# A change to a kernel

A Trainium2 kernel in Tile for eight cores. Each change is traced through the code before it is run; then its result is given, and at the end why.

## The inputs

From the reference program:

~~~python
D_MODEL = 1024
BATCH = 1
SEQ = 2048
DEPTH = 1
G_GROUPS = 8
G_WIDTH = 512
G_HEAD = G_WIDTH // G_GROUPS
CHUNK = 128
R_WIDTH = 512
R_HEAD = 64
R_HEADS = R_WIDTH // R_HEAD
DECAY_LORA = 32
AAA_LORA = 32
GATE_LORA = 96
D_FF = 4 * D_MODEL
ALPHA = (2.0 * DEPTH) ** 0.25
BETA = (8.0 * DEPTH) ** -0.25
LN_EPS = 1e-5
GN_EPS = 64e-5
R_SHIFT_COLS = 3 * R_WIDTH + DECAY_LORA + AAA_LORA + GATE_LORA
IN_COLS = 2 * G_WIDTH + R_SHIFT_COLS + 2 * D_MODEL
kernel_name = 'hybrid_gmlp_rwkv7_deepnorm_adaln'
_first_inputs = setup_float32
~~~

The reference program's inputs, by name, type and shape, before any split over the cores:

~~~text
x: bfloat16 [1, 2048, 1024]
c: bfloat16 [1, 1024]
w_ada: bfloat16 [1, 1024, 6144]
b_ada: bfloat16 [1, 6144]
w_in: bfloat16 [1, 1024, 4768]
b_in: bfloat16 [1, 4768]
g_ln_v: bfloat16 [1, 512]
b_ln_v: bfloat16 [1, 512]
w_spatial: bfloat16 [1, 8, 128, 128]
b_spatial: bfloat16 [1, 8, 128]
mu_shift: bfloat16 [1, 1696]
w0: bfloat16 [1, 512]
w_decay_up: bfloat16 [1, 32, 512]
a0: bfloat16 [1, 512]
w_aaa_up: bfloat16 [1, 32, 512]
w_gate_up: bfloat16 [1, 96, 512]
k_k: bfloat16 [1, 512]
k_a: bfloat16 [1, 512]
r_k: bfloat16 [1, 8, 64]
gn_gain: bfloat16 [1, 512]
gn_bias: bfloat16 [1, 512]
w_branch_a: bfloat16 [1, 512, 1024]
w_branch_b: bfloat16 [1, 512, 1024]
w_out: bfloat16 [1, 1024, 1024]
b_out: bfloat16 [1, 1024]
ln1_g: bfloat16 [1, 1024]
ln1_b: bfloat16 [1, 1024]
w_ff1: bfloat16 [1, 1024, 4096]
b_ff1: bfloat16 [1, 4096]
w_ff2: bfloat16 [1, 4096, 1024]
b_ff2: bfloat16 [1, 1024]
ln2_g: bfloat16 [1, 1024]
ln2_b: bfloat16 [1, 1024]
~~~

## The kernel

This version passes the check below. Parts that the changes do not touch are left out, as marked.

~~~python
import numpy as np
import concourse.bass as bass
import concourse.tile as tile
from concourse import mybir
from concourse.libnrt import PhysicalAddress
from concourse.replica_groups import get_dma_mask_from_physical, logical_to_physical_core_id
BF = mybir.dt.bfloat16
F32 = mybir.dt.float32
I32 = mybir.dt.int32
ALU = mybir.AluOpType
AF = mybir.ActivationFunctionType
AX = mybir.AxisListType
P = 128
D = 1024
TOK = 256
HALO = TOK + 1
KD = D // P
ALPHA = 2.0 ** 0.25
LN_EPS = 1e-5
GN_EPS = 64e-5
EM05 = float(np.exp(-0.5))
LAM = 40
GROUPS = [list(range(8))]
C_ID, C_MU, C_MK, C_MD, C_MO, C_BLK, C_CEN, C_HS, C_N = 0, 128, 256, 512, 640, 768, 896, 1024, 1536
def input_shard_spec():
    return {}
# ... lines 27 to 45 left out
def kernel(tc, ins, outs):
    nc = tc.nc
    PE, ACT, DVE, POOL, SP = nc.tensor, nc.scalar, nc.vector, nc.gpsimd, nc.sync
    out = outs[0]
    W = {k: v for k, v in ins.items()}
    from contextlib import ExitStack
    with ExitStack() as st:
        cpool = st.enter_context(tc.sbuf_pool(name="consts", bufs=1))
# ... lines 54 to 58 left out
        psum = st.enter_context(tc.psum_pool(name="psum", bufs=1))
        def mmps(shape=(P, 512), dt=F32, name="mm"):
            return psum.tile(list(shape), dt, name=name, tag="mm", bufs=2)
        def chps(shape=(P, 512), dt=F32, name="ch"):
            return psum.tile(list(shape), dt, name=name, tag="ch", bufs=4)
        def mk_alloc(pool):
            def alloc(shape, dt, name, tag=None, bufs=None):
                kw = {}
                if tag:
                    kw["tag"] = tag
                if bufs:
                    kw["bufs"] = bufs
                return pool.tile(list(shape), dt, name=name, **kw)
            return alloc
        A, B, C = mk_alloc(apool), mk_alloc(s1pool), mk_alloc(s2pool)
        con = cpool.tile([P, C_N], BF, name="con")
# ... lines 75 to 78 left out
        onef = cpool.tile([P, 8], F32, name="onef")
        DVE.memset(onef[:], 1.0)
        twos = cpool.tile([1, P], BF, name="twos")
        DVE.memset(twos[:], 2.0)
        ones = cpool.tile([1, P], BF, name="ones")
        DVE.memset(ones[:], 1.0)
        zrow = cpool.tile([P, 512], BF, name="zrow")
# ... lines 86 to 89 left out
        c_sb = cpool.tile([8, P], BF, name="c_sb")
        ACT.dma_start(out=c_sb[:], in_=W["c"].rearrange("o (k p) -> (o k) p", p=P))
        warm = cpool.tile([1, 8], F32, name="warm")
        ACT.activation(warm[:], onef[0:1, :], AF.Tanh)
        pid_a = ACT.partition_id()
        bada1 = cpool.tile([1, 256], BF, name="bada1")
# ... lines 96 to 101 left out
        id8 = cpool.tile([8, 8], BF, name="id8")
# ... lines 103 to 109 left out
        x_sb = apool.tile([P, 2, D], BF, name="x_sb")
# ... lines 111 to 114 left out
        wlora = cpool.tile([P, KD, 160], BF, name="wlora")
# ... lines 116 to 118 left out
        prows = [cpool.tile([P, P], BF, name=f"prow{i}") for i in range(2)]
# ... lines 120 to 123 left out
        def prm(eng, g, name, ap, n, width=P):
            pidx[name] = g * P + nrow[g]
            eng.dma_start(out=prows[g][nrow[g]:nrow[g] + n, 0:width], in_=ap)
            nrow[g] += n
        def rows(ap):
            return ap.rearrange("o (n p) -> (o n) p", p=P)
# ... lines 130 to 140 left out
        wgu = cpool.tile([96, 512], BF, name="wgu")
        def wcols(ap, c0):
            return ap[:, :, c0:c0 + 512]
        wo = W["w_out"].rearrange("o (k p) n -> p (o k) n", p=P)
# ... lines 145 to 166 left out
        wt = {}
        wdma = []
        NBUF = 5
        def load_next():
            i = len(wt)
            if i >= len(wlist):
                return
            key, tag, src = wlist[i]
            t = wpool.tile([P, src.shape[1], src.shape[2]], BF, name=f"w{i}", tag=tag, bufs=3 if tag == "w" else 2)
            if i == 0:
                DVE.tensor_copy(t[0:1, 0, 0:1], mrow[:, 0:1])
            if 0 < i < 3:
                with tc.issue_after(wdma[-1].ins):
                    wdma.append(SP.dma_start(out=t[:], in_=src))
            else:
                wdma.append(SP.dma_start(out=t[:], in_=src))
            wt[key] = t
        wup = cpool.tile([64, 512], BF, name="wup")
        SP.dma_start(out=wup[0:32, :], in_=W["w_decay_up"].rearrange("o k n -> (o k) n"))
        SP.dma_start(out=wup[32:64, :], in_=W["w_aaa_up"].rearrange("o k n -> (o k) n"))
        bada2 = cpool.tile([1, 512], BF, name="bada2")
        SP.dma_start(out=bada2[:], in_=W["b_ada"][:, bass.ds(pid_sp * 512 + 2048, 512)])
        neghalf = cpool.tile([P, 2], F32, name="neghalf")
        DVE.memset(neghalf[:], -0.5)
        lamb = cpool.tile([P, 1], F32, name="lamb")
        DVE.memset(lamb[:], -LAM * float(np.log(2.0)))
        flags = cpool.tile([P, 8], F32, name="flags")
        DVE.memset(flags[:], 1.0)
        DVE.memset(flags[:, 0:1], 0.0)
        flag = cpool.tile([P, 1], F32, name="flag")
# ... lines 197 to 199 left out
        def warm_pe(n, after):
            w = chps((P, 512), F32, "wrm")
            for _ in range(n):
                with tc.issue_after(after.ins):
                    PE.matmul(w[:], zrow[:, 0:P], zrow[:], start=True, stop=True)
        warm_pe(2, cps_ins)
        cth = cpool.tile([P, 8], F32, name="cth")
        cth_ins = ACT.activation(cth[:], cps[:], AF.Tanh, scale=0.5)
        cat = cpool.tile([P, 8], F32, name="cat")
        DVE.scalar_tensor_tensor(cat[:], cth[:], 1.0, cps[:], ALU.add, ALU.mult)
        cact = cpool.tile([P, 8], BF, name="cact")
# ... lines 211 to 214 left out
        mrow = cpool.tile([1, 256], BF, name="mrow")
# ... lines 216 to 218 left out
        with tc.issue_after(wdma[2].ins):
            def bcast_row(eng, ap, n, name):
                t = cpool.tile([P, n], BF, name=name)
                eng.dma_start(out=t[:], in_=ap.broadcast_to([P, n]))
                return t
            bo2 = cpool.tile([1, 1, D], BF, name="bo2")
# ... lines 225 to 228 left out
            bsp = cpool.tile([8, P], BF, name="bsp")
            SP.dma_start(out=bsp[:], in_=W["b_spatial"].rearrange("o g t -> (o g) t"))
            b_vg = cpool.tile([1, 512], BF, name="b_vg")
# ... lines 232 to 250 left out
        hx = cpool.tile([P, KD], F32, name="hx")
# ... lines 252 to 265 left out
        sh1 = cpool.tile([P, KD], F32, name="sh1")
        DVE.tensor_copy(sh1[:], mcp[:, 0:8])
        sc1 = cpool.tile([P, KD], F32, name="sc1")
        DVE.tensor_scalar(sc1[:], mcp[:, 8:16], 1.0, None, ALU.add)
        pc = cpool.tile([P, 2, P], F32, name="pc")
        def prm_cols(g):
            pps = mmps((P, P), BF, f"pps{g}")
            PE.transpose(pps[:], prows[g][:], ident)
            DVE.tensor_copy(pc[:, g, :], pps[:])
        def cols(name, n, i=0, rows_=slice(0, P)):
            j = pidx[name] + i
            return pc[rows_, j // P, j % P:j % P + n]
        def col(name, i=0, rows_=slice(0, P)):
            return cols(name, 1, i, rows_)
        hT = apool.tile([P, KD, HALO + 1], BF, name="hT")
        hh = cpool.tile([P, KD], F32, name="hh")
# ... lines 282 to 284 left out
        for k in range(KD):
            if k % 2:
                ACT.activation(hT[:, k, 1:HALO], xT[:, k, :], AF.Identity, bias=sh1[:, k:k + 1], scale=sc1[:, k:k + 1])
            else:
                DVE.tensor_scalar(hT[:, k, 1:HALO], xT[:, k, :], sc1[:, k:k + 1], sh1[:, k:k + 1], ALU.mult, ALU.add)
        ommu = cpool.tile([P, 14], F32, name="ommu")
        nid = cpool.tile([14, 14], BF, name="nid")
        nfl = cpool.tile([P, 1], F32, name="nfl")
        DVE.tensor_scalar(nfl[:], flag[:], 1.0, None, ALU.subtract)
        prm_cols(0)
        for a, bb, n, o in (("mu_rkv", "b_rkv", 12, 0), ("mu_l1", "b_l1", 2, 12)):
            DVE.tensor_scalar(ommu[:, o:o + n], cols(a, n), -1.0, 1.0, ALU.mult, ALU.add)
        DVE.tensor_scalar(nid[:], ident[0:14, 0:14], nfl[0:14, :], None, ALU.mult)
        w0h = cpool.tile([P, 4], F32, name="w0h")
        DVE.tensor_scalar(w0h[:], cols("w0", 4), 0.5, None, ALU.mult)
        a0h = cpool.tile([P, 4], F32, name="a0h")
        DVE.tensor_scalar(a0h[:], cols("a0", 4), 0.5, None, ALU.mult)
        kah = cpool.tile([P, 4], F32, name="kah")
        DVE.tensor_scalar(kah[:], cols("k_a", 4), 0.5, None, ALU.mult)
        kam = cpool.tile([P, 4], F32, name="kam")
        DVE.tensor_scalar(kam[:], cols("k_a", 4), -0.5, 1.0, ALU.mult, ALU.add)
        zk = C([P, 4, TOK], BF, "zk", tag="d4", bufs=4)
        zr = A([P, 4, TOK], BF, "zr", tag="zr")
# ... lines 308 to 312 left out
        def shifted(lhs, m, pj, wj, dst, alloc=chps):
            ps = alloc((P, HALO), F32, "zps")
            oj = (pj - pidx["b_rkv"]) if pj < pidx["b_rkv"] + 12 else 12 + pj - pidx["b_l1"]
            for k in range(KD):
                lastmm = PE.matmul(ps[0:m, :], lhs(k), hT[:, k, 0:HALO], start=(k == 0), stop=(k == KD - 1))
                if k == 5:
                    PE.matmul(ps[0:m, 0:1], prows[0][0:14, 0:m], nid[:, oj:oj + 1], start=False, stop=False)
# ... lines 320 to 322 left out
            ACT.activation(
                t1[rr, :], ps[rr, 0:TOK], AF.Identity, bias=pc[rr, 0, pj:pj + 1], scale=pc[rr, 0, wj:wj + 1]
            )
            DVE.scalar_tensor_tensor(
                dst, ps[rr, 1:HALO], ommu[rr, oj:oj + 1], t1[rr, :], ALU.mult, ALU.add
            )
        shifted(lambda k: wlora[:, k, 0:64], 64, pidx["b_l1"], pidx["mu_l1"], zl[0:64, :])
        for t in range(4):
            shifted(lambda k: wt["K"][:, k, t * P:(t + 1) * P], P, pidx["b_rkv"] + 4 + t, pidx["mu_rkv"] + 4 + t, zk[:, t, :])
        load_next()
        kks = C([P, 4, TOK], BF, "kks", tag="BG", bufs=4)
        for t in range(4):
            DVE.tensor_scalar(kks[:, t, :], zk[:, t, :], col("k_k", t), None, ALU.mult)
        sq = C([P, 4, TOK], BF, "sq", tag="KG", bufs=4)
        for t in range(4):
            POOL.tensor_tensor(sq[:, t, :], kks[:, t, :], kks[:, t, :], ALU.mult)
        def rsqrt(src, n, op, val, scale, name):
            x = B([P, n], F32, name + "x", tag="rqx")
            if op == "max":
                DVE.tensor_scalar(x[:], src, val, None, ALU.max)
            else:
                DVE.tensor_scalar(x[:], src, scale, val, ALU.mult, ALU.add)
            xm = B([P, n], F32, name + "m", tag="rqm")
            DVE.tensor_scalar(xm[:], x[:], -0.5, None, ALU.mult)
            s = B([P, n], I32, name + "s", tag="rqs")
            DVE.tensor_scalar(s[:], x[:].bitcast(I32), 1, None, ALU.arith_shift_right)
            y = B([P, n], I32, name + "y", tag="rqy")
            DVE.tensor_scalar(y[:], s[:], -1.0, float(0x5F3759DF), ALU.mult, ALU.add)
# ... lines 351 to 360 left out
        thx = zl[0:32, :]
        ACT.activation(thx, zl[0:32, :], AF.Tanh)
        thi = B([32, TOK], BF, "thi", tag="thi")
        DVE.tensor_copy(thi[:], thx)
# ... lines 365 to 367 left out
        f8 = B([P, 2, 1040], F32, "f8", tag="f8")
        ssp = mmps((P, 16), F32, "ssp")
        for c in range(2):
            for t in range(4):
# ... lines 372 to 380 left out
        for t in range(4):
            ps = mmps((P, TOK), F32, "dps")
            PE.matmul(ps[:], wup[0:32, t * P:(t + 1) * P], thi[:], start=True, stop=False)
            PE.matmul(ps[:], wup[0:32, t * P:(t + 1) * P], tlo[:], start=False, stop=True)
            ACT.activation(thd[:, t, :], ps[:], AF.Tanh, bias=w0h[:, t:t + 1], scale=0.5)
            ps = mmps((P, TOK), F32, "aps")
            PE.matmul(ps[:], wup[32:64, t * P:(t + 1) * P], zx[32:64, :], start=True, stop=True)
            ACT.activation(tha[:, t, :], ps[:], AF.Tanh, bias=a0h[:, t:t + 1], scale=0.5)
        d0 = C([P, 8, 130], BF, "d0", tag="BG", bufs=4)
        POOL.memset(d0[:], 1.0)
# ... lines 391 to 403 left out
        for h in range(2):
# ... lines 405 to 407 left out
            ACT.activation(E1[:, u], cm[:, u], AF.Exp)
            ACT.activation(E2[:, u], cm[:, u], AF.Exp, bias=lamb[:], scale=-1.0)
            e0_ins = ACT.activation(E0[:, u], cs[:, u], AF.Exp)
        with tc.issue_after(e0_ins.ins):
            ACT.activation(warm[:], onef[0:1, :], AF.Gelu_apprx_tanh)
        eL = B([P, 8], BF, "eL", tag="eL")
        DVE.tensor_scalar(eL[:], E1[:, :, 129:130].squeeze(2), float(2 ** LAM), None, ALU.mult)
        rtp = mmps((8, TOK), BF, "rtp")
        for c in range(2):
            PE.transpose(rtp[:, c * P:(c + 1) * P], rnb[:, c * 8:c * 8 + 8], ident)
# ... lines 418 to 420 left out
        for tt in range(2):
            ps = mmps((P, 2, TOK), F32, "rbp")
            for j in range(2):
                t = 2 * tt + j
# ... lines 425 to 430 left out
        for t in range(4):
            shifted(lambda k: wt["R"][:, k, t * P:(t + 1) * P], P, pidx["b_rkv"] + t, pidx["mu_rkv"] + t, zr[:, t, :])
        mps2 = chps((1, 512), F32, "mps2")
        for k in range(KD):
            with tc.issue_after(marks[-1].ins):
                PE.matmul(mps2[:], cact[:, k:k + 1], wt["ADA2"][:, k, :], start=(k == 0), stop=(k == KD - 1))
        load_next()
        mrow2 = cpool.tile([1, 512], BF, name="mrow2")
        DVE.tensor_tensor(mrow2[:], mps2[:], bada2[:], ALU.add)
        mall2 = A([1, 8, 512], BF, "mall2", tag="thg")
        with tc.collective(replica_groups=GROUPS, shared_outs=[mall2[:]], sems=1) as cc:
            (recv3,) = cc.sems
            inc = cc.remote_dma_broadcast_einops(mall2[:], mrow2[:], remote_sem=recv3, repeat="R p f -> S p R f")
            cc.wait_inc(recv3, inc, acquire=[mall2[:]])
        load_next()
        prm_cols(1)
        rkm = cpool.tile([P, 4, P], BF, name="rkm")
        for t in range(4):
            ACT.activation(rkm[:, t, :], con[:, C_BLK:C_BLK + 128], AF.Copy, scale=col("r_k", t))
        v4 = lambda a: a[:].rearrange("p t (c s) -> p t c s", c=2)
        e4 = lambda a, o: a[:].rearrange("p (t c) s -> p t c s", c=2)[:, :, :, o:o + 128]
        SI = B([P, 8, 1024], BF, "SI", tag="SI")
        AR = SI[:, 0:2, :].rearrange("p x (t c a s) -> p (x t) c a s", t=2, c=2, a=2)
        BS, KS, AT, RT, BH, KH = [SI[:, 2 + i, :].rearrange("p (t c s) -> p t c s", t=4, c=2) for i in range(6)]
# ... lines 455 to 475 left out
        ytile = [psum.tile([P, 4, 2, 64], F32, name=f"ybank{c}", tag=f"y{c}", bufs=1) for c in range(2)]
        for c in range(2):
            with tc.issue_after(e0_ins.ins):
                PE.matmul(ytile[c][:].rearrange("s t p d -> s (t p d)"), ones[:], zrow[0:1, :], start=True, stop=False)
        GT, MT, LAST = [], [], []
        m0 = C([P, 4, 64], BF, "m0", tag="m0")
# ... lines 482 to 484 left out
        def prods(pairs):
            ps = chps((P, 4, P), F32, "prod")
            for q in range(4):
                lh, rh = pairs(q)
                PE.matmul(ps[:, q, :], lh, rh, start=True, stop=True)
            return ps
        def evac(eng, dst, ps, add=None):
            if add is not None:
                DVE.tensor_tensor(dst, ps[:], add, ALU.add)
            elif eng is ACT:
                ACT.copy(dst, ps[:])
            else:
                DVE.tensor_copy(dst, ps[:])
        def run_pair(*gens):
            live = list(gens)
            while live:
                for g in list(live):
                    try:
                        next(g)
                    except StopIteration:
                        live.remove(g)
# ... lines 506 to 508 left out
        def late_pool():
            POOL.tensor_tensor(BH, BS, eLb, ALU.mult)
            POOL.tensor_tensor(KH, KS, eLb, ALU.mult)
            POOL.tensor_tensor(RT, v4(zr), e4(E0, 2), ALU.mult)
            for p in range(2):
                pr = slice(64 * p, 64 * p + 64)
                POOL.tensor_tensor(
                    dPL[pr], ident[pr, 64 * p:64 * p + 64].unsqueeze(1).broadcast_to([64, 8, 64]),
                    E0[pr, :, 129:130].broadcast_to([64, 8, 64]), ALU.mult,
                )
        def chunk(c):
# ... lines 520 to 522 left out
            def tok_major(src, name, dsts):
                ps = chps((P, 4, P), BF, name)
                for t in range(4):
                    PE.transpose(ps[:, t, :], src[:, t, c, :], ident)
                if len(dsts) == 1:
                    DVE.tensor_copy(dsts[0], ps[:])
                else:
                    for p in range(2):
                        DVE.tensor_copy(dsts[p], ps[:, :, p * 64:(p + 1) * 64])
# ... lines 532 to 534 left out
            GT.append(gt)
            last = [None, None]
            def item(p):
                pr = slice(64 * p, 64 * p + 64)
                nm = lambda s: f"{s}{c}{p}"
                def mk(name, tag):
                    return C([P, 4, P], BF, nm(name), tag=tag, bufs=2)[:]
                def mk1(name, tag):
                    if c == 0:
                        return mk(name, tag)
                    if not fq:
                        fq.append(B([P, 8, 4, P], BF, "fq", tag="f8"))
                    return fq[0][:, 3 * p + ("q0", "q1", "d8").index(tag)]
                def mk2(name, tag):
                    t_ = C([P, 2, 4, P], BF, nm(name), tag=tag, bufs=4)
                    return t_[:, 0], t_[:, 1]
                BG = C([P, 4, 256], BF, nm("BG"), tag="BG", bufs=4)
                for tt in range(2):
# ... lines 553 to 557 left out
                    DVE.tensor_tensor(BG[:, u, 0:P], ps[:, :, 0:P], mUb, ALU.mult)
                    ACT.activation(BG[:, u, P:256], ps[:, :, P:256], AF.Copy, scale=big)
                    POOL.affine_select(
                        out=BG[:, u, P:256], in_=BG[:, u, P:256], pattern=[[0, 2], [1, P]], compare_op=ALU.is_ge,
# ... lines 562 to 566 left out
                for t in range(4):
                    PE.matmul(ps[:, t, :], AR[pr, t, c, 0, :], BS[pr, t, c, :], start=True, stop=True)
                ACT.activation(Au[:], ps[:], AF.Copy, scale=big)
                Dm = mk1("Dm", "d8")
                DVE.tensor_tensor(Dm[:], Au[:], mDb, ALU.mult)
                OR = ORs[p]
                POOL.tensor_tensor(OR[:, :, 0:P], Au[:], mOb, ALU.mult)
                yield
                DT = BG[:, :, 0:P]
# ... lines 576 to 580 left out
                if p == 0:
                    ps = chps((P, 4, P), F32, "vtp")
                    for t in range(4):
                        PE.matmul(ps[:, t, :], zv[:, t, c * P:(c + 1) * P], con[:, C_CEN:C_CEN + 128], start=True, stop=True)
                    ACT.copy(Vtt[:], ps[:])
                yield
                KG = C([P, 4, 256], BF, nm("KG"), tag="KG", bufs=4)
                for tt in range(2):
# ... lines 589 to 593 left out
                    if tt:
                        DVE.tensor_tensor(KG[:, u:u + 2, :], ps[:], mKb, ALU.mult)
                        continue
                    ACT.activation(KG[:, u:u + 2, :], ps[:], AF.Copy, scale=big)
                    kg_ins = POOL.affine_select(
                        out=KG[:, u:u + 2, :].rearrange("p u (a s) -> p u a s", a=2),
# ... lines 600 to 602 left out
                if c == 0 and p == 1:
                    with tc.issue_after(kg_ins.ins):
                        late_pool()
                yield
# ... lines 607 to 616 left out
                for u in range(4):
                    PE.matmul(zps[:, u, :], KG[:, u, 0:P], Vts[p][:, u, :], start=True, stop=True)
                ACT.copy(OR[:, :, P + 64:256], zps[:])
                yield
                Q2 = mk1("Q2", "q0")
# ... lines 622 to 631 left out
                ET, E_ = mk2("ET", "d2")
# ... lines 633 to 656 left out
                    PE.matmul(ps[pr, t, :], V3[:, t, 0:64], bht[:, t, :], start=True, stop=True)
                DVE.tensor_tensor(mt[pr] if c else MTb[pr, :, 64 * p:64 * p + 64], ps[pr], dpl, ALU.add)
                if c == 0:
                    ps = chps((P, 4, 64), F32, "m0p")
                    for t in range(4):
                        PE.matmul(ps[pr, t, :], bht[:, t, :], V3[:, t, 0:64], start=True, stop=True)
                    DVE.tensor_tensor(m0[pr], ps[pr], dpl, ALU.add)
                    ps = chps((P, 4, 64), F32, "n0p")
                    for t in range(4):
                        PE.matmul(ps[pr, t, :], bht[:, t, :], V3[:, t, 64:128], start=True, stop=False)
                        PE.matmul(ps[pr, t, :], kht[:, t, :], Vt[:, t, :], start=False, stop=True)
                    ACT.copy(n0[pr], ps[pr])
                yield
                ps = chps((P, 4, P), F32, "gtp")
                for t in range(4):
                    PE.matmul(ps[pr, t, :], V3[:, t, 0:64], BG[:, t, P:256], start=True, stop=True)
                DVE.tensor_tensor(gt[pr], ps[pr], RT[pr, :, c, :], ALU.add)
                for t in range(4):
                    o = ytile[c][:, t, p, :]
                    PE.matmul(o, BG[:, t, P:256], V3[:, t, 64:128], start=False, stop=False)
                    PE.matmul(o, KG[:, t, P:256], Vt[:, t, :], start=False, stop=False)
            LAST.append(last)
            return [item(0), item(1)]
        items = chunk(0) + chunk(1)
        for g in items:
            next(g)
        for t in range(4):
            shifted(lambda k: wt["V"][:, k, t * P:(t + 1) * P], P, pidx["b_rkv"] + 8 + t, pidx["mu_rkv"] + 8 + t, zv[:, t, :], mmps)
        load_next()
        shifted(lambda k: wlora[:, k, 64:160], 96, pidx["b_l2"], pidx["mu_l2"], zg[0:96, :], mmps)
        rk1 = C([P, 4, TOK], BF, "rk1", tag="KG", bufs=4)
        POOL.tensor_tensor(rk1[:], zr[:], kp[:], ALU.mult)
        gB = A([P, 4, TOK], BF, "gB", tag="gB")
        for tt in range(2):
            ps = mmps((P, 2, TOK), F32, "bop")
            for j in range(2):
                t = 2 * tt + j
                PE.matmul(ps[:, j, :], rkm[:, t, :], rk1[:, t, :], start=True, stop=True)
            DVE.tensor_tensor(gB[:, 2 * tt:2 * tt + 2, :], ps[:], zv[:, 2 * tt:2 * tt + 2, :], ALU.mult)
        run_pair(*items)
        LAST = LAST[1]
        send = C([64, 8, P], BF, "send", tag="send")
        for p in range(2):
            pr = slice(64 * p, 64 * p + 64)
            bht, kht, Vt, V3 = LAST[p]
            ps = chps((64, 4, P), F32, "comp")
            for t in range(4):
                PE.matmul(ps[:, t, 0:64], m0[pr, t, :], MT[1][pr, t, :], start=True, stop=True)
                PE.matmul(ps[:, t, 64:128], MT[1][pr, t, :], n0[pr, t, :], start=True, stop=False)
                PE.matmul(ps[:, t, 64:128], bht[:, t, :], V3[:, t, 64:128], start=False, stop=False)
                PE.matmul(ps[:, t, 64:128], kht[:, t, :], Vt[:, t, :], start=False, stop=True)
            send_ins = DVE.tensor_copy(send[:, p * 4:p * 4 + 4, :], ps[:])
        mnall = B([64, 8, 8, P], BF, "mnall", tag="SI")
        with tc.collective(replica_groups=GROUPS, shared_outs=[mnall[:]], sems=1) as cc:
            (recv2,) = cc.sems
            inc = cc.remote_dma_broadcast_einops(mnall[:], send[:], remote_sem=recv2, repeat="R p u f -> S p R u f")
            arrived = cc.wait_inc(recv2, inc, acquire=[mnall[:]])
        sg = A([96, TOK], BF, "sg", tag="sg")
        sgt = A([96, TOK], BF, "sgt", tag="sgt")
        gG = A([P, 4, TOK], BF, "gG", tag="gG")
        with tc.issue_after(send_ins.ins):
            DVE.tensor_copy(sgt[0:1, 0:1], zg[0:1, 0:1])
        ACT.activation(sgt[:], zg[0:96, :], AF.Tanh, scale=0.5)
        DVE.tensor_scalar(sg[:], sgt[:], 0.5, 0.5, ALU.mult, ALU.add)
        for tt in range(2):
            ps = chps((P, 2, TOK), F32, "ggp")
            for j in range(2):
                t = 2 * tt + j
                PE.matmul(ps[:, j, :], wgu[:, t * P:(t + 1) * P], sg[:], start=True, stop=True)
            for j in range(2):
                t = 2 * tt + j
                ACT.activation(gG[:, t, :], ps[:, j, :], AF.Copy, scale=col("gn_gain", t))
                DVE.scalar_tensor_tensor(gB[:, t, :], gB[:, t, :], col("gn_bias", t), ps[:, j, :], ALU.add, ALU.mult)
        Sallt = B([64, 2, 8, 4, 64], BF, "Sall", tag="f8")
        Salls = [Sallt[:, p] for p in range(2)]
        Sst = C([P, 2, 4, 2, 64], BF, "Sst", tag="OR", bufs=4)
        POOL.memset(Sst[:], 0.0)
        for p in range(2):
            POOL.memset(Salls[p][:, 0], 0.0)
# ... lines 736 to 738 left out
        for r in range(1, 7):
            for p in range(2):
                ps = chps((64, 4, 64), F32, f"pfx{p}")
                prev = mview[p][:, 0, :, 64:128] if r == 1 else Salls[p][:, r]
                for t in range(4):
                    m_ = PE.matmul(ps[:, t, :], mview[p][:, r, t, 0:64], prev[:, t, :], start=True, stop=True)
                    if (r, p, t) == (1, 0, 0):
                        first_pfx = m_
                DVE.tensor_tensor(Salls[p][:, r + 1], ps[:], mview[p][:, r, :, 64:128], ALU.add)
        for p in range(2):
            DVE.tensor_copy(
                Sst[64 * p:64 * p + 64, 0, :, p, :],
                Salls[p][:, bass.ds(pid_v, 1)].rearrange("j o t i -> j (o t) i"),
            )
        ps = chps((P, 4, P), F32, "s1p")
        for t in range(4):
            PE.matmul(ps[:, t, :], MTb[:, t, :], Sst[:, 0, t].rearrange("j p i -> j (p i)"), start=True, stop=True)
        for p in range(2):
            pr = slice(64 * p, 64 * p + 64)
            DVE.tensor_tensor(Sst[pr, 1, :, p, :], ps[pr, :, 64 * p:64 * p + 64], n0[pr], ALU.add)
        ybT = A([P, 4, TOK], BF, "ybT", tag="zr")
        ysum = C([P, 16], F32, "ysum", tag="ysum")
        yv = [ytile[c][:].rearrange("s t p d -> s (t p) d") for c in range(2)]
        for c in range(2):
            for t in range(4):
                PE.matmul(
                    ytile[c][:, t].rearrange("s p d -> s (p d)"), GT[c][:, t, :],
                    Sst[:, c, t].rearrange("j p i -> j (p i)"), start=False, stop=(t == 3),
                )
            ysq = C([P, 8, 64], BF, "ysq", tag="q0", bufs=2)
            ACT.activation(ysq[:], yv[c], AF.Square)
            DVE.tensor_reduce(ysum[:, 8 * c:8 * c + 8], ysq[:], AX.X, ALU.add)
        rg = rsqrt(ysum[:], 16, "add", GN_EPS, 1.0 / 64.0, "rg")
        for c in range(2):
            yn = C([P, 8, 64], BF, "yn", tag="q1", bufs=2)
            DVE.tensor_tensor(yn[:], yv[c], rg[:, 8 * c:8 * c + 8].unsqueeze(2).broadcast_to([P, 8, 64]), ALU.mult)
            yps = chps((P, 4, P), BF, "yps")
            for t in range(4):
                PE.transpose(yps[:, t, :], yn[:].rearrange("s h d -> s (h d)")[:, t * P:(t + 1) * P], ident)
            y1 = C([P, 4, P], BF, "y1", tag="V3", bufs=4)
            cs_ = slice(c * P, (c + 1) * P)
            DVE.tensor_tensor(y1[:], yps[:], gG[:, :, cs_], ALU.mult)
            DVE.tensor_tensor(ybT[:, :, cs_], y1[:], gB[:, :, cs_], ALU.add)
        yaT = A([P, 4, TOK], BF, "yaT", tag="yaT")
        vns = []
        for a in range(2):
            ps = mmps((P, 512), F32, "vps")
            for k in range(KD):
                PE.matmul(ps[:], hT[:, k, 1 + a * P:1 + (a + 1) * P], wt["VG"][:, k, :], start=(k == 0), stop=False)
            PE.matmul(ps[:], ones[:], b_vg[:], start=False, stop=True)
            vg = A([P, 512], F32, "vg", tag="vg", bufs=1)
            with tc.issue_after(e0_ins.ins):
                ACT.activation(vg[:], ps[:], AF.Gelu_apprx_tanh)
            s6 = A([P, 6], F32, "s6", tag="s6", bufs=2)
            DVE.bn_stats(s6[:], vg[:])
            mv = A([P, 2], F32, "mv", tag="mv", bufs=2)
            DVE.bn_aggr(mv[:], s6[:])
            vr = A([P, 1], F32, "vr", tag="vr", bufs=2)
            DVE.tensor_scalar(vr[:], mv[:, 1:2], LN_EPS, None, ALU.add)
            rs = A([P, 1], F32, "rs", tag="rs", bufs=2)
            POOL.tensor_tensor(rs[:], vr[:], neghalf[:, 0:1], ALU.pow)
            vn = A([P, 512], BF, "vn", tag="vn", bufs=1)
            DVE.tensor_scalar(vn[:], vg[:], mv[:, 0:1], rs[:], ALU.subtract, ALU.mult)
            vn2 = vn
            POOL.tensor_tensor(vn2[:], vn[:], glv[:], ALU.mult)
            vn3 = A([P, 512], BF, "vn3", tag="vn3", bufs=2)
            POOL.tensor_tensor(vn3[:], vn2[:], blv[:], ALU.add)
            vns.append(vn3)
        load_next()
        wsT = A([P, 8, P], BF, "wsT", tag="wsT")
        wps = mmps((P, 8, P), BF, "wps")
        for g in range(8):
            PE.transpose(wps[:, g, :], wsp[:, g, :], ident)
        ACT.copy(wsT[:], wps[:])
        POOL.affine_select(
            out=wsT[:], in_=wsT[:], pattern=[[0, 8], [1, P]], compare_op=ALU.is_ge, fill=0.0, base=0,
            channel_multiplier=-1,
        )
        bgh = cpool.tile([P, 16], F32, name="bgh")
        DVE.tensor_scalar(bgh[:], cols("b_g", 16), 0.5, None, ALU.mult)
        mf2 = mall2[:].rearrange("p r f -> p (r f)")
        gt1h = cpool.tile([P, D], F32, name="gt1h")
        gt2b = cpool.tile([P, D], F32, name="gt2b")
        for j in range(2):
            ps = mmps((P, 512), F32, "g1p")
            PE.matmul(ps[:], ones[:], mf2[:, j * 512:(j + 1) * 512], start=True, stop=True)
            ACT.activation(gt1h[:, j * 512:(j + 1) * 512], ps[:], AF.Copy, scale=0.5 / ALPHA)
            ps = mmps((P, 512), F32, "g2p")
            PE.matmul(ps[:], ones[:], mf2[:, 3072 + j * 512:3072 + (j + 1) * 512], start=True, stop=True)
            ACT.copy(gt2b[:, j * 512:(j + 1) * 512], ps[:])
        m2p = mmps((P, 16), F32, "m2p")
        for k in range(16):
            PE.matmul(m2p[:, k:k + 1], mf2[:, 1024 + k * P:1024 + (k + 1) * P], ones[:, 0:1], start=True, stop=True)
        m2s = cpool.tile([P, 16], F32, name="m2s")
        ACT.copy(m2s[:], m2p[:])
        gc = cpool.tile([P, KD], F32, name="gc")
        bc = cpool.tile([P, KD], F32, name="bc")
        s2 = cpool.tile([P, KD], F32, name="s2")
        DVE.tensor_scalar(s2[:], m2s[:, 8:16], 1.0, None, ALU.add)
        DVE.tensor_tensor(gc[:], s2[:], cols("ln1_g", 8), ALU.mult)
        DVE.tensor_tensor(bc[:], s2[:], cols("ln1_b", 8), ALU.mult)
        DVE.tensor_tensor(bc[:], bc[:], m2s[:, 0:8], ALU.add)
        for q in range(4):
            w_ = wt["O1"][:, 2 * q:2 * q + 2, :]
            with tc.issue_after(send_ins.ins):
                DVE.tensor_tensor(w_, w_, gt1h[:, 512:1024].unsqueeze(1).broadcast_to([P, 2, 512]), ALU.mult)
        for q in range(2):
            w_ = wt["O0"][:, 4 * q:4 * q + 4, :]
            with tc.issue_after(arrived.ins):
                POOL.tensor_tensor(w_, w_, gt1h[:, 0:512].unsqueeze(1).broadcast_to([P, 4, 512]), ALU.mult)
        with tc.issue_after(arrived.ins):
            POOL.tensor_tensor(bo2[:, 0], bo2[:, 0], gt1h[0:1, :], ALU.mult)
        thgt = A([P, 2, 8, TOK], BF, "thgt", tag="thg")
        thg = [thgt[:, i] for i in range(2)]
        for i in range(2):
            for j in range(2):
                for t in range(4):
                    ps = mmps((P, TOK), F32, "gps")
                    for k in range(KD):
                        with ExitStack() as order:
                            if i * 8 + j * 4 + t >= 15:
                                order.enter_context(tc.issue_after(first_pfx.ins))
                            PE.matmul(ps[:], wt[f"G{2 * i + j}"][:, k, t * P:(t + 1) * P], hT[:, k, 1:HALO], start=(k == 0), stop=(k == KD - 1))
                    ct = j * 4 + t
                    ACT.activation(thg[i][:, ct, :], ps[:], AF.Tanh, bias=bgh[:, i * 8 + ct:i * 8 + ct + 1], scale=0.5)
                load_next()
        uT = A([P, 4, TOK], BF, "uT", tag="uT")
        for t in range(4):
            ps = mmps((P, TOK), F32, "ups")
            for k in range(KD):
                PE.matmul(ps[:], wt["U"][:, k, t * P:(t + 1) * P], hT[:, k, 1:HALO], start=(k == 0), stop=(k == KD - 1))
            with tc.issue_after(e0_ins.ins):
                ACT.activation(uT[:, t, :], ps[:], AF.Gelu_apprx_tanh, bias=col("b_u", t))
        load_next()
        for a in range(2):
            ps = mmps((P, 4, P), F32, "sps")
            for t in range(4):
                PE.matmul(ps[:, t, :], con[0:8, C_HS + t * P:C_HS + (t + 1) * P], bsp[:], start=True, stop=False)
                for p in range(2):
                    g = 2 * t + p
                    PE.matmul(
                        ps[64 * p:64 * p + 64, t, :], vns[a][:, g * 64:(g + 1) * 64], wsT[:, g, :], start=False, stop=True
                    )
            DVE.tensor_tensor(yaT[:, :, a * P:(a + 1) * P], ps[:], uT[:, :, a * P:(a + 1) * P], ALU.mult)
        ma = A([P, 8, TOK], BF, "ma", tag="ma")
        for cc2 in range(4):
            ps = mmps((P, 2, TOK), F32, "pap")
            for j in range(2):
                ct = 2 * cc2 + j
                for k in range(4):
                    PE.matmul(ps[:, j, :], wt["BA"][:, k, ct * P:(ct + 1) * P], yaT[:, k, :], start=(k == 0), stop=(k == 3))
            DVE.scalar_tensor_tensor(ma[:, 2 * cc2:2 * cc2 + 2, :], thg[0][:, 2 * cc2:2 * cc2 + 2, :], 1.0, ps[:], ALU.add, ALU.mult)
        load_next()
        mid.close()
        latepool = st.enter_context(tc.sbuf_pool(name="late", bufs=1, reuse_waits="tile"))
        L = mk_alloc(latepool)
        rb = {}
        for nme in ("ln1_g", "ln1_b", "ln2_g", "ln2_b"):
            rb[nme] = L([P, D], BF, "rb_" + nme)
            POOL.dma_start(out=rb[nme][:], in_=W[nme].broadcast_to([P, D]))
        def layer_norm_stats(h, name, pcs, eps=LN_EPS):
            st6 = L([P, len(pcs), 6], F32, name + "6", tag=name + "6", bufs=2)
            for j, (c0, n) in enumerate(pcs):
                DVE.bn_stats(st6[:, j, :], h(j, c0, n))
            mv = L([P, 2], F32, name + "mv", tag=name + "mv", bufs=2)
            DVE.bn_aggr(mv[:], st6[:].rearrange("p a b -> p (a b)"))
            ve = L([P, 1], F32, name + "ve", tag=name + "ve", bufs=2)
            DVE.tensor_scalar(ve[:], mv[:, 1:2], eps, None, ALU.add)
            rs = L([P, 1], F32, name + "rs", tag=name + "rs", bufs=2)
            POOL.tensor_tensor(rs[:], ve[:], neghalf[:, 0:1], ALU.pow)
            return mv, rs
# ... lines 910 to 912 left out
        B1 = L([P, D], F32, "B1")
        POOL.tensor_scalar(G1[:], rb["ln1_g"][:], ALPHA, None, ALU.mult)
        POOL.tensor_scalar(B1[:], rb["ln1_b"][:], ALPHA, None, ALU.mult)
        tb2 = L([P, D], F32, "tb2", tag="h1", bufs=2)
        POOL.tensor_tensor(tb2[:], gt2b[:], bff[:], ALU.mult)
        POOL.tensor_tensor(B1[:], B1[:], tb2[:], ALU.add)
        hm = L([P, 2, KD, TOK], BF, "hm", tag="hm")
        mT, h2T = hm[:, 0], hm[:, 1]
        res = L([P, 2, D], F32, "res", tag="res")
        for a in range(2):
            ts_ = slice(a * P, (a + 1) * P)
            for cc2 in range(2):
                ps = mmps((P, 4, P), F32, "pbp")
                for j in range(4):
                    ct = 4 * cc2 + j
                    for k in range(4):
                        PE.matmul(ps[:, j, :], wt["BB"][:, k, ct * P:(ct + 1) * P], ybT[:, k, ts_], start=(k == 0), stop=(k == 3))
                sl = slice(4 * cc2, 4 * cc2 + 4)
                mb = L([P, 4, P], BF, "mb", tag="mb", bufs=2)
                DVE.scalar_tensor_tensor(mb[:], thg[1][:, sl, ts_], 1.0, ps[:], ALU.add, ALU.mult)
                DVE.tensor_tensor(mT[:, sl, ts_], mb[:], ma[:, sl, ts_], ALU.add)
        load_next()
        ops = []
        for a in range(2):
            ts_ = slice(a * P, (a + 1) * P)
            ops.append([])
            for j in range(2):
# ... lines 940 to 943 left out
                for k in range(KD):
                    om = PE.matmul(ps[:], mT[:, k, ts_], wt[f"O{j}"][:, k, :], start=False, stop=(k == KD - 1))
                    if (j, k) == (1, 4 if a else KD - 1):
                        last_op = om
                ops[a].append(ps)
        load_next()
        load_next()
        for a in range(2):
            mv, rs = layer_norm_stats(lambda j, c0, n: ops[a][j][:], "l1", ((0, 512), (512, 512)), LN_EPS / ALPHA ** 2)
            n1 = L([P, D], BF, "n1", tag="n1", bufs=2)
            nmr = L([P, 1], F32, "nmr", tag="nmr", bufs=2)
            DVE.scalar_tensor_tensor(nmr[:], mv[:, 0:1], -1.0, rs[:], ALU.mult, ALU.mult)
            DVE.tensor_scalar(n1[:, 0:512], ops[a][0][:], mv[:, 0:1], rs[:], ALU.subtract, ALU.mult)
            ACT.activation(n1[:, 512:1024], ops[a][1][:], AF.Identity, bias=nmr[:], scale=rs[:])
            for j in range(2):
                tp = chps((P, 4, P), BF, "n1p")
                for k in range(4):
                    c0 = (4 * j + k) * P
                    with tc.issue_after(last_op.ins):
                        PE.transpose(tp[:, k, :], n1[:, c0:c0 + P], ident)
                for k in range(4):
                    kk = 4 * j + k
                    d = h2T[:, kk, a * P:(a + 1) * P]
                    if j:
                        ACT.activation(d, tp[:, k, :], AF.Identity, bias=bc[:, kk:kk + 1], scale=gc[:, kk:kk + 1])
                    else:
                        DVE.tensor_scalar(d, tp[:, k, :], gc[:, kk:kk + 1], bc[:, kk:kk + 1], ALU.mult, ALU.add)
            POOL.tensor_tensor(res[:, a, :], n1[:], G1[:], ALU.mult)
            POOL.tensor_tensor(res[:, a, :], res[:, a, :], B1[:], ALU.add)
        ff = L([P, 32, TOK], BF, "ff", tag="ff")
        for a in range(2):
            for i in range(3):
                rl = L([P, 4, P], BF, "rl", tag="rl", bufs=3)
                for t in range(4):
                    if t % 2:
                        ps = psum.tile([P, P], F32, name="f1s", tag=f"y{t // 2}", bufs=1)
                    else:
                        ps = mmps((P, P), F32, "f1s")
                    for k in range(KD):
                        PE.matmul(
                            ps[:], wt[f"F1{i}"][:, k, t * P:(t + 1) * P], h2T[:, k, a * P:(a + 1) * P],
                            start=(k == 0), stop=(k == KD - 1),
                        )
                    ACT.activation(rl[:, t, :], ps[:], AF.Relu, bias=col("b_ff1", i * 4 + t))
                DVE.tensor_tensor(ff[:, i * 4:i * 4 + 4, a * P:(a + 1) * P], rl[:], rl[:], ALU.mult)
                if a:
                    load_next()
        for i in range(3, 8):
            for jj in range(2):
                rl = L([P, 2, TOK], BF, "rl2", tag="rl", bufs=3)
                for j in range(2):
                    t = 2 * jj + j
                    ps = (chps if j else mmps)((P, TOK), F32, "f1p")
                    for k in range(KD):
                        PE.matmul(ps[:], wt[f"F1{i}"][:, k, t * P:(t + 1) * P], h2T[:, k, :], start=(k == 0), stop=(k == KD - 1))
                    ACT.activation(rl[:, j, :], ps[:], AF.Relu, bias=col("b_ff1", i * 4 + t))
                ct = i * 4 + 2 * jj
                DVE.tensor_tensor(ff[:, ct:ct + 2, :], rl[:], rl[:], ALU.mult)
            load_next()
        pieces = [[(0, 512), (512, 512)], [(0, 512), (512, 256), (768, 256)]]
        f2 = [
            [chps((P, 512), F32, f"f2a{j}") for j in range(2)],
            [psum.tile([P, 512], F32, name=f"f2b{j}", tag=f"y{j}", bufs=1) for j in range(2)] + [mmps((P, 256), F32, "f2b2")],
        ]
        def ff2_part(a, j, k0, k1):
            c0, n = pieces[a][j]
            for k in range(k0, k1):
                PE.matmul(
                    f2[a][j][:, 0:n], ff[:, k, a * P:(a + 1) * P], wt[f"F2{k // 4}"][:, k % 4, c0:c0 + n],
                    start=(k == 0), stop=(k == 31),
                )
        for i in range(3):
            for a in range(2):
                for j in range(len(pieces[a])):
                    ff2_part(a, j, 4 * i, 4 * i + 4)
            load_next()
        ov = out.rearrange("o (r a p) (h d) -> p (o r) a h d", a=2, p=P, h=2)
        gats = [L([P, 8, D], BF, "gat", tag="gat"), L([P, 8, 512], BF, "gath0", tag="hm"), L([P, 8, 512], BF, "gath1", tag="gat1")]
        def gather(cc, q, dst, of):
            for arm in tc.SwitchCoreId([mybir.EngineType.Pool, mybir.EngineType.SP], n=128):
# ... lines 1024 to 1031 left out
                if rank == 0:
                    cc.wait_inc(cc.sems[q], sum(bin(m).count("1") for m in masks), acquire=[gats[q][:]])
                    SP.dma_start(out=dst, in_=gats[q][:])
        cc = st.enter_context(tc.collective(replica_groups=GROUPS, shared_outs=[g[:] for g in gats], sems=3))
        for a in range(2):
            ho = L([P, D], F32, "ho", tag="h1", bufs=2)
            for j, (c0, n) in enumerate(pieces[a]):
                sl = slice(c0, c0 + n)
                ff2_part(a, j, 12, 32)
                DVE.tensor_tensor(ho[:, sl], f2[a][j][:, 0:n], gt2b[:, sl], ALU.mult)
                DVE.tensor_tensor(ho[:, sl], res[:, a, sl], ho[:, sl], ALU.add)
            mv, rs = layer_norm_stats(lambda j, c0, n: ho[:, c0:c0 + n], "l2", pieces[a])
# ... lines 1044 to 1056 left out
            on = L([P, 512], BF, "on", tag="n1", bufs=2)
            ACT.activation(on[:], ho[:, hi], AF.Identity, bias=nmr[:], scale=rs[:])
            on2 = L([P, 512], BF, "on2", tag="mb", bufs=2)
            DVE.tensor_tensor(on2[:], on[:], g_[:, hi], ALU.mult)
# ... lines 1061 to 1066 left out
~~~

## The check

Each version is built for the chip and then run in the instruction-level simulator with its race detector on. The run must end, and the outputs must be finite and agree with the reference within bounds. A version can fail by a data race, a semaphore race, a deadlock, NaN or inf, wrong values, a read of memory that it has not written, or a refusal by the build. The simulator fills memory that was never written with NaN and refuses most reads of bytes that still belong to an earlier tile. Tile gives a tile its slot at its first write; tiles of one tag take their slots in the order in which the code first writes them, while other ready work may be reordered; a deadlock over slots is found when the kernel is built. The race detector takes semaphore waits and drains, with what follows from them, as order. Queue order serves between TensorE's matmuls and transposes, except in the row-tile case below; on another engine it does not order a compute instruction's write after an earlier compute instruction's read, whatever the distance. It also counts as data races, when nothing orders them, two engines on one PSUM bank and 32-partition quadrant, reads included; two matmuls from different row tiles of one tiling mode into one bank and quadrant; and two Pool instructions in which different Q7 cores both read or both write the same 16 partitions, the cores being counted from each operand's start partition. A wait on an engine's compute instruction covers its earlier compute instructions. Most reads of SBUF or PSUM bytes last written under another tensor's name are refused, padding included.

## Change 1, to the kernel above

~~~diff
--- before.py
+++ after.py
@@ -693,6 +693,28 @@
                 t = 2 * tt + j
                 PE.matmul(ps[:, j, :], rkm[:, t, :], rk1[:, t, :], start=True, stop=True)
             DVE.tensor_tensor(gB[:, 2 * tt:2 * tt + 2, :], ps[:], zv[:, 2 * tt:2 * tt + 2, :], ALU.mult)
+        mf2 = mall2[:].rearrange("p r f -> p (r f)")
+        gt1h = cpool.tile([P, D], F32, name="gt1h")
+        gt2b = cpool.tile([P, D], F32, name="gt2b")
+        for j in range(2):
+            ps = mmps((P, 512), F32, "g1p")
+            PE.matmul(ps[:], ones[:], mf2[:, j * 512:(j + 1) * 512], start=True, stop=True)
+            ACT.activation(gt1h[:, j * 512:(j + 1) * 512], ps[:], AF.Copy, scale=0.5 / ALPHA)
+            ps = mmps((P, 512), F32, "g2p")
+            PE.matmul(ps[:], ones[:], mf2[:, 3072 + j * 512:3072 + (j + 1) * 512], start=True, stop=True)
+            ACT.copy(gt2b[:, j * 512:(j + 1) * 512], ps[:])
+        m2p = mmps((P, 16), F32, "m2p")
+        for k in range(16):
+            PE.matmul(m2p[:, k:k + 1], mf2[:, 1024 + k * P:1024 + (k + 1) * P], ones[:, 0:1], start=True, stop=True)
+        m2s = cpool.tile([P, 16], F32, name="m2s")
+        ACT.copy(m2s[:], m2p[:])
+        gc = cpool.tile([P, KD], F32, name="gc")
+        bc = cpool.tile([P, KD], F32, name="bc")
+        s2 = cpool.tile([P, KD], F32, name="s2")
+        DVE.tensor_scalar(s2[:], m2s[:, 8:16], 1.0, None, ALU.add)
+        DVE.tensor_tensor(gc[:], s2[:], cols("ln1_g", 8), ALU.mult)
+        DVE.tensor_tensor(bc[:], s2[:], cols("ln1_b", 8), ALU.mult)
+        DVE.tensor_tensor(bc[:], bc[:], m2s[:, 0:8], ALU.add)
         run_pair(*items)
         LAST = LAST[1]
         send = C([64, 8, P], BF, "send", tag="send")
@@ -786,7 +808,7 @@
             for k in range(KD):
                 PE.matmul(ps[:], hT[:, k, 1 + a * P:1 + (a + 1) * P], wt["VG"][:, k, :], start=(k == 0), stop=False)
             PE.matmul(ps[:], ones[:], b_vg[:], start=False, stop=True)
-            vg = A([P, 512], F32, "vg", tag="vg", bufs=1)
+            vg = A([P, 512], BF, "vg", tag="vg", bufs=2)
             with tc.issue_after(e0_ins.ins):
                 ACT.activation(vg[:], ps[:], AF.Gelu_apprx_tanh)
             s6 = A([P, 6], F32, "s6", tag="s6", bufs=2)
@@ -816,28 +838,22 @@
         )
         bgh = cpool.tile([P, 16], F32, name="bgh")
         DVE.tensor_scalar(bgh[:], cols("b_g", 16), 0.5, None, ALU.mult)
-        mf2 = mall2[:].rearrange("p r f -> p (r f)")
-        gt1h = cpool.tile([P, D], F32, name="gt1h")
-        gt2b = cpool.tile([P, D], F32, name="gt2b")
-        for j in range(2):
-            ps = mmps((P, 512), F32, "g1p")
-            PE.matmul(ps[:], ones[:], mf2[:, j * 512:(j + 1) * 512], start=True, stop=True)
-            ACT.activation(gt1h[:, j * 512:(j + 1) * 512], ps[:], AF.Copy, scale=0.5 / ALPHA)
-            ps = mmps((P, 512), F32, "g2p")
-            PE.matmul(ps[:], ones[:], mf2[:, 3072 + j * 512:3072 + (j + 1) * 512], start=True, stop=True)
-            ACT.copy(gt2b[:, j * 512:(j + 1) * 512], ps[:])
-        m2p = mmps((P, 16), F32, "m2p")
-        for k in range(16):
-            PE.matmul(m2p[:, k:k + 1], mf2[:, 1024 + k * P:1024 + (k + 1) * P], ones[:, 0:1], start=True, stop=True)
-        m2s = cpool.tile([P, 16], F32, name="m2s")
-        ACT.copy(m2s[:], m2p[:])
-        gc = cpool.tile([P, KD], F32, name="gc")
-        bc = cpool.tile([P, KD], F32, name="bc")
-        s2 = cpool.tile([P, KD], F32, name="s2")
-        DVE.tensor_scalar(s2[:], m2s[:, 8:16], 1.0, None, ALU.add)
-        DVE.tensor_tensor(gc[:], s2[:], cols("ln1_g", 8), ALU.mult)
-        DVE.tensor_tensor(bc[:], s2[:], cols("ln1_b", 8), ALU.mult)
-        DVE.tensor_tensor(bc[:], bc[:], m2s[:, 0:8], ALU.add)
+        thgt = A([P, 2, 8, TOK], BF, "thgt", tag="thg")
+        thg = [thgt[:, i] for i in range(2)]
+        def gates(i):
+            for j in range(2):
+                for t in range(4):
+                    ps = mmps((P, TOK), F32, "gps")
+                    for k in range(KD):
+                        with ExitStack() as order:
+                            if i * 8 + j * 4 + t >= 13:
+                                order.enter_context(tc.issue_after(first_pfx.ins))
+                            PE.matmul(ps[:], wt[f"G{2 * i + j}"][:, k, t * P:(t + 1) * P], hT[:, k, 1:HALO], start=(k == 0), stop=(k == KD - 1))
+                    ct = j * 4 + t
+                    ACT.activation(thg[i][:, ct, :], ps[:], AF.Tanh, bias=bgh[:, i * 8 + ct:i * 8 + ct + 1], scale=0.5)
+                load_next()
+        gates(0)
+        gates(1)
         for q in range(4):
             w_ = wt["O1"][:, 2 * q:2 * q + 2, :]
             with tc.issue_after(send_ins.ins):
@@ -848,20 +864,6 @@
                 POOL.tensor_tensor(w_, w_, gt1h[:, 0:512].unsqueeze(1).broadcast_to([P, 4, 512]), ALU.mult)
         with tc.issue_after(arrived.ins):
             POOL.tensor_tensor(bo2[:, 0], bo2[:, 0], gt1h[0:1, :], ALU.mult)
-        thgt = A([P, 2, 8, TOK], BF, "thgt", tag="thg")
-        thg = [thgt[:, i] for i in range(2)]
-        for i in range(2):
-            for j in range(2):
-                for t in range(4):
-                    ps = mmps((P, TOK), F32, "gps")
-                    for k in range(KD):
-                        with ExitStack() as order:
-                            if i * 8 + j * 4 + t >= 15:
-                                order.enter_context(tc.issue_after(first_pfx.ins))
-                            PE.matmul(ps[:], wt[f"G{2 * i + j}"][:, k, t * P:(t + 1) * P], hT[:, k, 1:HALO], start=(k == 0), stop=(k == KD - 1))
-                    ct = j * 4 + t
-                    ACT.activation(thg[i][:, ct, :], ps[:], AF.Tanh, bias=bgh[:, i * 8 + ct:i * 8 + ct + 1], scale=0.5)
-                load_next()
         uT = A([P, 4, TOK], BF, "uT", tag="uT")
         for t in range(4):
             ps = mmps((P, TOK), F32, "ups")
~~~

### Trace

1. Hunks in diff order.
 - Hunk 1 inserts the `mf2`/`gt1h`/`gt2b`/`m2s`/`gc`/`bc`/`s2` block before `run_pair(*items)`. It uses PSUM tag "mm" (5 tiles), `cpool` tiles, reads of `mall2`, and `cols("ln1_g", 8)`, `cols("ln1_b", 8)`.
 - Hunk 2 turns `vg` from F32, bufs=1 into BF, bufs=2.
 - Hunk 3 removes the block from its old place and puts `thgt` (tag "thg") and the gate loops there as `gates(0)`, `gates(1)`. The `issue_after(first_pfx.ins)` threshold falls from 15 to 13.
 - Hunk 4 removes the old gate loops, so the `O1`, `O0` and `bo2` scalings now follow the gates.

2. Does each moved read have a writer under its name? `mall2` is filled by the broadcast, closed by `cc.wait_inc(recv3, inc, acquire=[mall2[:]])`, traced before the item loop. `mf2` spans 8*512 = 4096 columns. The reads are 0..1023, 3072..4095 and 1024 + 15*128 + 127 = 3071 at most, so all are in bounds. `ones` is memset at the start. `cols` reads `pc[:, g, :]`, and `prm_cols(0)` and `prm_cols(1)` are both traced before the new place. The `prm` calls that fill `pidx` are left out, but `prm_cols(1)` already transposes whole finished rows by then.

3. Can the earlier read of `mall2` hang across cores? TensorE is held until all eight `mrow2` rows arrive. Each core's row comes from `mps2` and `bada2` by `DVE.tensor_tensor(mrow2[:], ...)`, and the broadcast is traced before `items = chunk(0) + chunk(1)`. No sender's row needs a result of `run_pair` or of the second collective, so no circle forms. The lines that fill `marks` are left out; they precede `mps2`.

4. "mm" slots, bufs=2. The order is bop(tt=0) slot 0, bop(tt=1) slot 1, g1p(0) 0, g2p(0) 1, g1p(1) 0, g2p(1) 1, m2p 0. g1p(0) waits for the DVE read of bop(0), which writes `gB`; m2p waits for the ACT read of g1p(1). Each evacuation needs only earlier work. The visible item code takes "ch" tiles, and some item lines are left out. Each tile owns a bank, 512 fp32 = 2 KiB, so ACT evacuating one bank does not meet TensorE in the other. In m2p each `start=True` clears only bits; the 16 columns are single complete matmuls, so data stays.

5. Does a name in the inserted block disturb the generators? `j`, `k` and `ps` are rebound in the outer function. In the visible lines `item(p)` assigns its own `ps`, `t`, `pr`, and `c` belongs to `chunk`. `gc`, `bc` and `s2` appear in no visible item line.

6. `vg`. Bytes per partition: 512*4*1 = 2048 before, 512*2*2 = 2048 after, so no growth. ACT writes bf16 to SBUF, which is legal. `DVE.bn_stats(s6[:], vg[:])` reads bf16 into an F32 result, and `DVE.tensor_scalar(vn[:], vg[:], mv[:, 0:1], rs[:], ...)` has two F32 pointer scalars of one dtype, as the Trainium skill's VectorE page requires. For a=1 the second slot is written while a=0 may still be read; they are separate bytes. `vn` keeps bufs=1, and its second write waits for the Pool reads of the first, a tracked dependency. Are values at risk? Rounding gelu output to bf16 adds about 2^-9 relative error, the size of the rounding that `vn` in BF already takes.

7. `thgt` takes tag "thg" from `mall2`. Its first write is gate 0's `ACT.activation(thg[i][:, ct, :], ...)`. The last visible readers of `mall2` are the m2p matmuls, traced far earlier, and the release depends on all of them. The scalings now behind the gates read `gt1h`, not `mall2`.

8. Gate loops. Trip i=0,j=0,t=0 reads `wt["G0"]`; the middle trip i=1,j=0 reads G2; the last, i=1,j=1,t=3, has index 15. The number of `load_next()` calls before the first gate is unchanged, since neither the `mf2` block nor the scalings contain one, so the keys exist. `bgh` is written just above. Four calls still occur, in the same order. `wt["O1"]` and `wt["O0"]` were keyed before the old gates, and their tiles stay live until the `om` matmuls, so a later load cannot take their slots before the scaling.

9. Does threshold 13 make a cycle? Gates 13, 14, 15 follow `first_pfx`, a TensorE matmul traced earlier. It needs `mnall` and "ch" slots, whose earlier holders are comp and ggp; neither needs G3, a later "mm" tile or `thgt`. The "mm" queue after gate 12 merely waits. The scalings after `send_ins` and `arrived` also have no gate as input, and no gate reads their output.

10. Weighing: no certain or likely fault remains. The riskiest new access is the early read of `mall2` through `mf2`, closed by `cc.wait_inc(recv3, inc, acquire=[mall2[:]])`; next is bf16 `vg` against the value bounds, where the error is small. The forecast is that the version passes, the leftover doubt lying in unseen item lines and slot order.

Verdict before the run: it passes the check (chance of passing: 87 in 100).

### Result

The version passed the check.

## Why change 1 passed

A near version deadlocked:

~~~text
concourse.bass_interp.DeadlockException: Deadlock detected!
Tile w10_1803 (needed by I-1804, InstDMACopy from kernel.py::182) is waiting for a slot of tag 'w' of pool 'weights' (bufs=3); all of that tag's slots are held by w5_398, w7_588, w8_745.
Tile w17_2242 (needed by I-2243, InstDMACopy from kernel.py::182) is waiting for a slot of tag 'wo' of pool 'weights' (bufs=2); all of that tag's slots are held by w6_579, w9_1746.
Tile thgt_1762 (needed by I-1772, InstActivation from kernel.py::831) is waiting for a slot of tag 'thg' of pool 'acts' (bufs=1); all of that tag's slots are held by mall2_583.
[cut]
~~~

From that version to this one:

~~~diff
--- before.py
+++ after.py
@@ -694,4 +694,26 @@
                 PE.matmul(ps[:, j, :], rkm[:, t, :], rk1[:, t, :], start=True, stop=True)
             DVE.tensor_tensor(gB[:, 2 * tt:2 * tt + 2, :], ps[:], zv[:, 2 * tt:2 * tt + 2, :], ALU.mult)
+        mf2 = mall2[:].rearrange("p r f -> p (r f)")
+        gt1h = cpool.tile([P, D], F32, name="gt1h")
+        gt2b = cpool.tile([P, D], F32, name="gt2b")
+        for j in range(2):
+            ps = mmps((P, 512), F32, "g1p")
+            PE.matmul(ps[:], ones[:], mf2[:, j * 512:(j + 1) * 512], start=True, stop=True)
+            ACT.activation(gt1h[:, j * 512:(j + 1) * 512], ps[:], AF.Copy, scale=0.5 / ALPHA)
+            ps = mmps((P, 512), F32, "g2p")
+            PE.matmul(ps[:], ones[:], mf2[:, 3072 + j * 512:3072 + (j + 1) * 512], start=True, stop=True)
+            ACT.copy(gt2b[:, j * 512:(j + 1) * 512], ps[:])
+        m2p = mmps((P, 16), F32, "m2p")
+        for k in range(16):
+            PE.matmul(m2p[:, k:k + 1], mf2[:, 1024 + k * P:1024 + (k + 1) * P], ones[:, 0:1], start=True, stop=True)
+        m2s = cpool.tile([P, 16], F32, name="m2s")
+        ACT.copy(m2s[:], m2p[:])
+        gc = cpool.tile([P, KD], F32, name="gc")
+        bc = cpool.tile([P, KD], F32, name="bc")
+        s2 = cpool.tile([P, KD], F32, name="s2")
+        DVE.tensor_scalar(s2[:], m2s[:, 8:16], 1.0, None, ALU.add)
+        DVE.tensor_tensor(gc[:], s2[:], cols("ln1_g", 8), ALU.mult)
+        DVE.tensor_tensor(bc[:], s2[:], cols("ln1_b", 8), ALU.mult)
+        DVE.tensor_tensor(bc[:], bc[:], m2s[:, 0:8], ALU.add)
         run_pair(*items)
         LAST = LAST[1]
@@ -832,26 +854,4 @@
                 load_next()
         gates(0)
-        mf2 = mall2[:].rearrange("p r f -> p (r f)")
-        gt1h = cpool.tile([P, D], F32, name="gt1h")
-        gt2b = cpool.tile([P, D], F32, name="gt2b")
-        for j in range(2):
-            ps = mmps((P, 512), F32, "g1p")
-            PE.matmul(ps[:], ones[:], mf2[:, j * 512:(j + 1) * 512], start=True, stop=True)
-            ACT.activation(gt1h[:, j * 512:(j + 1) * 512], ps[:], AF.Copy, scale=0.5 / ALPHA)
-            ps = mmps((P, 512), F32, "g2p")
-            PE.matmul(ps[:], ones[:], mf2[:, 3072 + j * 512:3072 + (j + 1) * 512], start=True, stop=True)
-            ACT.copy(gt2b[:, j * 512:(j + 1) * 512], ps[:])
-        m2p = mmps((P, 16), F32, "m2p")
-        for k in range(16):
-            PE.matmul(m2p[:, k:k + 1], mf2[:, 1024 + k * P:1024 + (k + 1) * P], ones[:, 0:1], start=True, stop=True)
-        m2s = cpool.tile([P, 16], F32, name="m2s")
-        ACT.copy(m2s[:], m2p[:])
-        gc = cpool.tile([P, KD], F32, name="gc")
-        bc = cpool.tile([P, KD], F32, name="bc")
-        s2 = cpool.tile([P, KD], F32, name="s2")
-        DVE.tensor_scalar(s2[:], m2s[:, 8:16], 1.0, None, ALU.add)
-        DVE.tensor_tensor(gc[:], s2[:], cols("ln1_g", 8), ALU.mult)
-        DVE.tensor_tensor(bc[:], s2[:], cols("ln1_b", 8), ALU.mult)
-        DVE.tensor_tensor(bc[:], bc[:], m2s[:, 0:8], ALU.add)
         gates(1)
         for q in range(4):
~~~

The easiest place to break was the tag "thg" of the acts pool, one slot shared by `mall2` and `thgt`. Gate 0's `ACT.activation(thg[i][:, ct, :], ...)` is the first write to `thgt`, so it must wait until every reader of `mall2` is done. Those readers are the `g1p`, `g2p` and `m2p` matmuls through `mf2`. This version writes the whole `mf2` block before `run_pair(*items)`, ahead of both gate calls, so nothing that frees the slot waits behind a gate.

The near version called `gates(0)` before that block. Its message says "thgt_1762 ... is waiting for a slot of tag 'thg' of pool 'acts' (bufs=1)", held by `mall2_583`. The closing half of the cycle is not named, as the message is cut. It follows from the printed lines: `gates(0)` takes eight `gps` tiles of the two-slot tag "mm" ahead of `g1p`, and each is evacuated only into `thgt`, so `g1p`, later in the same tag, could not get a slot to read `mall2`. The waits of `w10_1803` and `w17_2242` are likely consequences.

The deciding rule is the check's: tiles of one tag are first written in code order. That a release depends on all accessors belongs to Tile. The two versions differ only in where this block stands, so bf16 `vg` and threshold 13 did not cause the deadlock.

On a chip. No chip run of this version is shown, and a pass in the simulator leaves that open.

The trace in hindsight. The forecast was right. Step 7 decided it: the `m2p` matmuls, last readers of `mall2`, stand before the first write to `thgt`. Step 4 adds the "mm" order that lets them run.



Step 2 relied on left-out `prm` calls for `pidx`, step 3 on the left-out lines that fill `marks`, and steps 4 and 5 on partly unseen item code. In step 9 the lines just ahead of the prefix loop are left out too. The pass settles, for the simulator, that bf16 `vg` stays within the bounds, that threshold 13 closes no cycle, and that the early `mall2` read does not hang.

To carry over. When blocks move around a tile that reuses a one-slot tag, check that every reader of the old tile comes before the new tile's first write, and that those readers' PSUM slots do not queue behind tiles whose evacuation needs that write.
